# A change to a kernel

A Trainium2 kernel in raw Bass. Each change is traced through the code before it is run; then its result is given, and at the end why.

## The inputs

From the reference program:

~~~python
D_MODEL = 1024
BATCH = 1
SEQ = 256
DEPTH = 1
CHUNK = 64
Q_BLOCK = 128
NORM_EPS = 1e-6
FOX_HEADS = 8
FOX_HEAD_DIM = 64
FOX_WIDTH = FOX_HEADS * FOX_HEAD_DIM
MLA_HEADS = 8
MLA_NOPE_DIM = 64
MLA_ROPE_DIM = 32
MLA_V_DIM = 64
MLA_Q_RANK = 256
MLA_KV_RANK = 128
MLA_QK_DIM = MLA_NOPE_DIM + MLA_ROPE_DIM
MLA_WIDTH = MLA_HEADS * MLA_V_DIM
ROPE_THETA = 10000.0
N_BRANCHES = 2
N_EXPERTS = 32
TOP_K = 4
EXPERT_FF = 1024
SWIGLU_LIMIT = 7.0
SWIGLU_ALPHA = 1.702
EXPERT_BLOCK = 256
IN_SIZES = (FOX_WIDTH, FOX_WIDTH, FOX_WIDTH, FOX_HEADS, MLA_Q_RANK, MLA_KV_RANK + MLA_ROPE_DIM, N_BRANCHES * D_MODEL)
IN_COLS = FOX_WIDTH * 3 + FOX_HEADS + MLA_Q_RANK + MLA_KV_RANK + MLA_ROPE_DIM + N_BRANCHES * D_MODEL
kernel_name = 'hybrid_fox_mla_gated_moe_block'
_drawn_inputs = setup_inputs
def setup_inputs(seed: int = 0) -> dict:
    key = jax.random.key(seed)
    ks = jax.random.split(key, 24)
    f32 = jnp.float32
    L = DEPTH
    def nrm(k, shape, scale):
        return jax.random.normal(k, shape, f32) * scale
    def gain(k, shape):
        return 1.0 + 0.05 * jax.random.normal(k, shape, f32)
    x = jax.random.normal(ks[0], (BATCH, SEQ, D_MODEL), f32)
    offsets = jax.random.randint(ks[1], (BATCH, 1), 0, 8192, dtype=jnp.int32)
    positions = offsets + jnp.arange(SEQ, dtype=jnp.int32)[None, :]
    return {
        'x': x,
        'positions': positions,
        'g_attn_norm': gain(ks[2], (L, D_MODEL)),
        'w_in': nrm(ks[3], (L, D_MODEL, IN_COLS), D_MODEL ** -0.5),
        'b_fgate': 3.0 + 0.5 * jax.random.normal(ks[4], (L, FOX_HEADS), f32),
        'g_q_a': gain(ks[5], (L, MLA_Q_RANK)),
        'w_q_b': nrm(ks[6], (L, MLA_Q_RANK, MLA_HEADS * MLA_QK_DIM), MLA_Q_RANK ** -0.5),
        'g_kv_a': gain(ks[7], (L, MLA_KV_RANK)),
        'w_kv_b': nrm(ks[8], (L, MLA_KV_RANK, MLA_HEADS * (MLA_NOPE_DIM + MLA_V_DIM)), MLA_KV_RANK ** -0.5),
        'w_fox_out': nrm(ks[9], (L, FOX_WIDTH, D_MODEL), FOX_WIDTH ** -0.5),
        'w_mla_out': nrm(ks[10], (L, MLA_WIDTH, D_MODEL), MLA_WIDTH ** -0.5),
        'b_merge': nrm(ks[11], (L, N_BRANCHES, D_MODEL), 0.1),
        'w_o': nrm(ks[12], (L, D_MODEL, D_MODEL), D_MODEL ** -0.5),
        'g_ffn_norm': gain(ks[13], (L, D_MODEL)),
        'w_router': nrm(ks[14], (L, D_MODEL, N_EXPERTS), D_MODEL ** -0.5),
        'b_router': nrm(ks[15], (L, N_EXPERTS), 0.01),
        'w_gu': nrm(ks[16], (L, N_EXPERTS, D_MODEL, 2 * EXPERT_FF), D_MODEL ** -0.5),
        'b_gu': nrm(ks[17], (L, N_EXPERTS, 2 * EXPERT_FF), 0.01),
        'w_down': nrm(ks[18], (L, N_EXPERTS, EXPERT_FF, D_MODEL), EXPERT_FF ** -0.5),
        'b_down': nrm(ks[19], (L, N_EXPERTS, D_MODEL), 0.01),
        'g_final': gain(ks[20], (D_MODEL,)),
    }
def setup_inputs(seed=0):
    import zlib
    import numpy as np
    out = dict(_drawn_inputs(seed))
    spreads = {}
    factors = {'b_gu': 8.0, 'b_down': 8.0}
    for name, (base, spread) in spreads.items():
        noise = np.random.default_rng([zlib.crc32(name.encode()), seed]).standard_normal(out[name].shape)
        drawn = base * np.exp(spread * noise) if base else spread * noise
        out[name] = __import__('jax').numpy.asarray(drawn.astype(out[name].dtype))
    for name, factor in factors.items():
        out[name] = (out[name] * factor).astype(out[name].dtype)
    return out
~~~

## The kernel

This version passes the check below. Parts that the changes do not touch are left out, as marked.

~~~python
from contextlib import ExitStack
import numpy as np
import concourse.bass as bass
from concourse import mybir
F32 = mybir.dt.float32
F32R = mybir.dt.float32r
BF16 = mybir.dt.bfloat16
I32 = mybir.dt.int32
U32 = mybir.dt.uint32
ALU = mybir.AluOpType
ACT = mybir.ActivationFunctionType
AX_X = mybir.AxisListType.X
P = 128
D = 1024
SEQ = 256
TT = SEQ // P
KT = D // P
HEADS = 8
HD = 64
FOX = HEADS * HD
ROPE = 32
HALF = ROPE // 2
QK = HD + ROPE
Q_RANK = 256
KV_RANK = 128
NE = 32
TOPK = 4
FF = 1024
LIMIT = 7.0
ALPHA = 1.702
EPS = 1e-6
THETA = 10000.0
MASKED = -1e30
COL_SMALL = 3 * FOX
N_SMALL = HEADS + Q_RANK + KV_RANK + ROPE
COL_GATE = COL_SMALL + N_SMALL
SLOT = 4096
RING = 8
PRE = 13
PER_E = 6
UNROLL = 4
BODY = UNROLL * PER_E
AHEAD = RING + 2
PRE_RING = 5
SLOT_AT = [3, 8, 9, 4, 0, 1, 2, 5, 6, 7]
SLOT_AT += [SLOT_AT[_q] for _q in (0, 1, 2, 3, 4, 5, 6, 7, 0, 1, 2, 3, 8, 9)]
FEW = 64
TWO_PI = [6.28125, 0.001934051513671875, 1.2509822845458984e-06, 3.1886e-09]
TWO_PI[3] = 2.0 * float(np.pi) - sum(TWO_PI[:3])
MAGIC = 12582912.0
USES = ([(f"xT{i}", i) for i in range(4)] + [("vecT", 7)] + [("small0", 4), ("small1", 5)]
# ... lines 52 to 63 left out
USES += ([(f"fo{i}", i) for i in range(4)] + [(f"mo{i}", 4 + i) for i in range(4)]
         + [(f"o{i}", i) for i in range(4)] + [(f"hT{i}", 4 + i) for i in range(4)]
         + [("rl0", 0), ("rl1", 1), ("pos", 2), ("wT", 3), ("bgT", 4)])
BANK, NTH = {}, {}
_n = [0] * 8
# ... lines 69 to 71 left out
BANK_USES = list(_n)
C_SMALL, C_Q, C_K, C_V, C_QKV, C_G, C_FO, C_MO, C_O = 0, 1, 2, 3, 4, 5, 9, 10, 11
SPLIT = [C_Q, C_K, C_V] + [C_G + _i for _i in range(4)] + [C_FO, C_MO, C_O, C_O + 1]
HALF_OF = {_c: 2 * _i for _i, _c in enumerate(SPLIT)}
HALF_END = (["qk1", "qk3", "qk5", "qk7", 1, "v1"] + [f"gate{_i}" for _i in range(1, 16, 2)]
            + ["fo1", "fo3", "mo1", "mo3", 2, 3, 4, "o3"])
CONSTS = 53
CONSTS_PE = 19
def build(nc, x_in, pos_in, g_attn, w_in, b_fgate, g_q_a, w_q_b, g_kv_a, w_kv_b, w_fox_out, w_mla_out,
          b_merge, w_o, g_ffn, w_router, b_router, w_gu, b_gu, w_down, b_down, g_final, out):
    ctx = ExitStack()
    def sb(name, shape, dt=F32):
        return ctx.enter_context(nc.sbuf_tensor(name, shape, dt))
    def sem(name):
        return ctx.enter_context(nc.semaphore(name))
    with ExitStack() as first:
        def early(name, shape, dt=F32R):
            return first.enter_context(nc.sbuf_tensor(name, shape, dt))
# ... lines 90 to 107 left out
    tiny = sb("tiny", [P, 64])
    zeros = sb("zeros", [1, 512], BF16)
    vecT = sb("vecT", [P, 27])
    bf = sb("bf", [P, HEADS])
# ... lines 112 to 115 left out
    BR = 2 * HEADS
# ... lines 117 to 122 left out
    most = sb("most", [1, 1], I32)
    posm = sb("posm", [P, TT, NE + 2])
    wt = sb("wt", [P, TT, NE + 2])
    def part(off, shape):
        n = int(np.prod(shape))
        v = arena[:, off:off + n]
        if len(shape) == 2:
            return v.rearrange("p (a b) -> p a b", a=shape[0])
        if len(shape) == 3:
            return v.rearrange("p (a b c) -> p a b c", a=shape[0], b=shape[1])
        return v
    hT = part(0, [KT, SEQ])
    gates = part(2048, [2 * KT, SEQ])
    qf = part(6144, [4, SEQ])
    kf = part(7168, [4, SEQ])
    vf = part(8192, [TT, FOX])
    qm = part(9216, [HEADS, SEQ])
    km = part(11264, [HEADS, SEQ])
    vm = part(13312, [TT, FOX])
    ropetmp = part(14336, [4, TT, HEADS * HALF])
    qlT = part(15360, [2, SEQ])
    ckT = part(15872, [SEQ])
    trig = part(16128, [4, TT * 2 * HALF])
    qtok = hn[:, :, 0:768]
    spj = part(9216, [TT, N_SMALL])
    kcat = part(9216 + TT * N_SMALL, [TT, QK])
    vec = part(9216 + TT * N_SMALL + TT * QK, [P])
    bias_q = part(4096, [HEADS // 2, SEQ])
    bias_k = part(5120, [HEADS // 2, SEQ])
    gbig = part(5120, [D])
    extra = [arena[:, 6144 + SLOT * i:6144 + SLOT * (i + 1)] for i in range(2)]
    su = part(0, [TT, P])
    sw = part(256, [TT, P])
    pw = part(512, [SEQ])
    xg = part(1024, [KT, P])
    av = part(4096, [KT, FEW])
    raw = part(2048, [2, 512])
    ysb = part(3072, [D])
    gt = part(15360, [KT, FEW])
    bg_raw = part(14336, [2 * FF])
    spare = sm[:, :, :].rearrange("p a b -> p (a b)")
    wr = spare[:, 512:768].rearrange("p (k e) -> p k e", k=KT)
    bgT = spare[:, 0:512].rearrange("p (e j) -> p e j", e=NE)
    sg = part(15872, [KT, FEW])
    ut = part(14336, [KT, FEW])
    gl = part(14848, [KT, FEW])
    squares = part(2048, [D])
    gfin = gbig
    psum = ctx.enter_context(nc.psum_tensor("psum", [P, 8 * 512], F32))
    bank = [psum[:, 512 * b:512 * b + 512] for b in range(8)]
    def nmax(b, t):
        return tiny[:, 40 + 2 * b + t:41 + 2 * b + t]
    def rsum(b, t):
        return tiny[:, 32 + 2 * b + t:33 + 2 * b + t]
    def ntop(t):
        return tiny[:, 52 + t:53 + t]
    def tsum(t):
        return tiny[:, 44 + t:45 + t]
    def fz(i):
        return fgt[:, i, :]
    square_scratch = part(14336, [512])
    lg = part(2048, [TT, NE])
    top8 = part(2112, [TT, 8])
    topf = part(2128, [TT, 8])
    topw = part(2144, [TT, TOPK])
    chosen = part(2160, [TT, NE])
    hot = part(2240, [TT, TOPK, NE])
    def steps_of(rounds):
        return [(u, r) for u in range(UNROLL) for r in range(rounds)]
    halves = ((0, slice(0, FEW)), (1, slice(FEW, P)))
    gate_bank, up_bank, out_bank, turn_bank = bank[0], bank[1], bank[2], bank[3]
    kv_here = sem("kv_here")
    x_here = [sem(f"x_here{t}") for t in range(TT)]
    vec_here = sem("vec_here")
# ... lines 197 to 226 left out
    prob_ready = sem("prob_ready")
    merged = sem("merged")
    gates_sig = sem("gates_sig")
    top_ready = sem("top_ready")
    top_exp = sem("top_exp")
    sel_ready = sem("sel_ready")
    wt_ready = sem("wt_ready")
    most_ready = sem("most_ready")
    rest_zero = sem("rest_zero")
    bias_ready = sem("bias_ready")
    h_hi = sem("h_hi")
    h_split = sem("h_split")
    w_hi = sem("w_hi")
    w_split = sem("w_split")
    w_used = sem("w_used")
    merged_hi = sem("merged_hi")
    merged_split = sem("merged_split")
    s_ready = sem("s_ready")
    chunk_done = sem("chunk_done")
    gu_part = sem("gu_part")
    y_part = sem("y_part")
    raw_ready = sem("raw_ready")
    turned = sem("turned")
    gate_read = sem("gate_read")
    up_read = sem("up_read")
    g_ready = sem("g_ready")
    sig_ready = sem("sig_ready")
    av_ready = sem("av_ready")
    tr_done = sem("tr_done")
    p_ready = sem("p_ready")
    gather_done = sem("gather_done")
    xg_ready = sem("xg_ready")
    y_ready = sem("y_ready")
    scattered = sem("scattered")
    x_final = sem("x_final")
    x_gained = sem("x_gained")
    rstd_ready = sem("rstd_ready")
    out_ready = [sem(f"out_ready{t}") for t in range(TT)]
    stored = sem("stored")
    def chunk_here(eng, c):
        eng.wait_ge(slot_in[c % PRE_RING], 16 * (c // PRE_RING + 1))
    def half_used(eng, j):
        if isinstance(HALF_END[j], str):
            bank_full(eng, HALF_END[j])
        else:
            eng.wait_ge(w_used, HALF_END[j])
    def half_raw(j):
        c, h = SPLIT[j // 2], j % 2
        if c == C_V:
            return cols(c)[:, 4 * h:4 * h + 4, :]
        if c >= C_O:
            return rows(c)[:, 2 * h:2 * h + 2, :]
        if c >= C_FO:
            return rows(c)[:, :, 512 * h:512 * h + 512]
        return cols(c)[:, :, 256 * h:256 * h + 256]
    def half_split(j):
        k = half_raw(j).shape[1]
        return [w[:, j % 2, :].rearrange("p (k n) -> p k n", k=k) for w in ws]
    def expert_chunk_here(eng, it, p):
        s = SLOT_AT[p]
        before = len([c for c in range(PRE) if c % PRE_RING == s]) + SLOT_AT[:p].count(s)
        eng.wait_ge(slot_in[s], it * (16 * SLOT_AT.count(s)) + 16 * (before + 1))
    def take_bank(eng, name):
        if NTH[name]:
            eng.wait_ge(read[BANK[name]], NTH[name])
    def bank_full(eng, name):
        eng.wait_ge(written[BANK[name]], NTH[name] + 1)
    def was_read(eng, name):
        eng.wait_ge(read[BANK[name]], NTH[name] + 1)
    def chunk(c):
        return ring[:, c % PRE_RING, :]
# ... lines 298 to 300 left out
    def cols(c):
        return chunk(c).rearrange("p (k n) -> p k n", k=KT)
    def rows(c):
        return chunk(c).rearrange("p (k n) -> p k n", k=4)
    def expert_slot(p):
        s = SLOT_AT[p]
        return ring[:, s, :] if s < RING else extra[s - RING]
    def gate_up(p):
        return expert_slot(p).rearrange("p (k n) -> p k n", k=2)
    def down_rows(p):
        return expert_slot(p).rearrange("p (k n) -> p k n", k=4)
# ... lines 312 to 316 left out
    def _(sp):
# ... lines 318 to 321 left out
        def load(c, pairs):
            for dst, src in pairs:
                sp.dma_start(dst, src).then_inc(slot_in[c % PRE_RING], 16)
# ... lines 325 to 333 left out
        def chunk_read(c):
            if c in HALF_OF:
                sp.wait_ge(w_split, HALF_OF[c] + 2)
            else:
                bank_full(sp, {C_SMALL: "small1", C_QKV: "vm1"}[c])
# ... lines 339 to 344 left out
        def load_expert(n, it=None):
            e, k = n // PER_E, n % PER_E
            p = n % BODY
            ee = e if it is None else it * UNROLL + e
            if k < 4:
                src = w_gu_v[:, bass.ds(ee, 1), 2 * k:2 * k + 2, :].rearrange("p a k f -> p (a k) f")
                dst = gate_up(p)
            else:
                src = w_dn_v[:, bass.ds(ee, 1), 4 * (k - 4):4 * (k - 4) + 4, :].rearrange("p a k n -> p (a k) n")
                dst = down_rows(p)
            sp.dma_start(dst, src).then_inc(slot_in[SLOT_AT[p]], 16)
        def last_in_slot(n):
            return next(q for q in range(n - 1, -1, -1) if SLOT_AT[q % BODY] == SLOT_AT[n % BODY])
# ... lines 358 to 366 left out
        turns = (NE * PER_E - AHEAD) // BODY
        with sp.Fori(0, turns) as it:
            for n in range(AHEAD, AHEAD + BODY):
                sp.wait_ge(chunk_done, it * BODY + (last_in_slot(n) + 1))
# ... lines 371 to 380 left out
    def _(pool):
        k = 0
        def step(ins):
            nonlocal k
            k += 1
            ins.then_inc(consts, 1)
            pool.wait_ge(consts, k)
        step(pool.memset(ident[:, :], 0.0))
        step(pool.affine_select(out=ident[:, :], in_=ident[:, :], compare_op=ALU.not_equal, fill=1.0,
                                base=0, pattern=[[-1, P]], channel_multiplier=1))
        step(pool.memset(ones[:, :], 1.0))
        step(pool.affine_select(out=upto[:, :], in_=ones[:, :], compare_op=ALU.is_ge, fill=0.0,
                                base=0, pattern=[[1, P]], channel_multiplier=-1))
        step(pool.affine_select(out=below[:, :], in_=ones[:, :], compare_op=ALU.is_gt, fill=0.0,
                                base=0, pattern=[[1, P]], channel_multiplier=-1))
        step(pool.memset(zeros[:, :], 0.0))
        step(pool.memset(mask[:, :, :], 0.0))
        for b in (0, 2):
# ... lines 399 to 410 left out
        step(pool.iota(iota[:, :], [[1, SEQ]], base=0, channel_multiplier=0,
                       allow_small_or_imprecise_dtypes=True))
        for t in range(TT):
            for i in range(HALF):
                step(pool.memset(trig[:, 0, t * 2 * HALF + i:t * 2 * HALF + i + 1],
                                 float(np.float32(THETA ** (-i / HALF)))))
        step(pool.memset(posm[:, :, NE:NE + 2], -1.0))
        step(pool.memset(wt[:, :, NE:NE + 2], 0.0))
        assert k == CONSTS
        was_read(pool, "cT")
        for h in range(HEADS):
            lo = HD * (h % 2)
# ... lines 423 to 428 left out
        for lo in (NE, 2 * NE):
            pool.memset(ysb[lo:2 * lo, :], 0.0).then_inc(rest_zero, 1)
        bank_full(pool, "rl1")
        for lo in (NE, 2 * NE):
            pool.memset(pw[lo:2 * lo, :], 0.0).then_inc(rest_zero, 1)
    @block.scalar
    def _(act):
# ... lines 436 to 443 left out
        def root_of_mean(t, n):
            act.wait_ge(ms_x, n + 1)
            nc.scalar.activation(tiny[:, 4 + t:5 + t], tiny[:, 2 + t:3 + t], ACT.Sqrt).then_inc(rt_x, 1)
# ... lines 447 to 451 left out
        def evac(name, dst, src, scale=None):
            bank_full(act, name)
            nc.scalar.activation(dst, src, ACT.Copy, **({} if scale is None else {"scale": scale}))\
              .then_inc(read[BANK[name]], 1)
        was_read(act, "vecT")
        for i in (2, 3):
            bank_full(act, f"xT{i}")
# ... lines 459 to 462 left out
        def split_hi(j, pieces=(0, 1)):
            chunk_here(act, SPLIT[j // 2])
            if j >= 2:
                half_used(act, j - 2)
            for i in pieces:
                hi, raw_half = half_split(j)[0], half_raw(j)
                k = hi.shape[1] // 2
                nc.scalar.activation(hi[:, i * k:i * k + k, :], raw_half[:, i * k:i * k + k, :], ACT.Copy)\
                  .then_inc(w_hi, 1)
        for i in range(4):
            was_read(act, f"xT{i}")
        nc.scalar.activation(hs[0][:, :, :], hT[:, :, :], ACT.Copy).then_inc(h_hi, 1)
        split_hi(0)
        split_hi(1)
        was_read(act, "small1")
        for t in range(TT):
            nc.scalar.activation(square_scratch[:, 0:Q_RANK], spj[:, t, 8:8 + Q_RANK], ACT.Square,
# ... lines 480 to 516 left out
        for i in range(2 * HEADS):
# ... lines 518 to 526 left out
            split_hi(7 + (i + 1) // 2, (1 - i % 2,))
        was_read(act, f"gate{2 * HEADS - 1}")
        for i in (0, 2, 1, 3):
            nc.scalar.activation(gates[:, 4 * i:4 * i + 4, :], gates[:, 4 * i:4 * i + 4, :], ACT.Sigmoid)\
# ... lines 531 to 543 left out
        act.dma_start(wr, w_router[0].rearrange("(k p) n -> p k n", p=P)).then_inc(late_here, 16)
        act.dma_start(bg_raw[0:NE, :], b_gu[0]).then_inc(bias_here, 16)
        act.dma_start(ysb[0:NE, :], b_down[0]).then_inc(bias_here, 16)
        split_hi(20)
        split_hi(21)
        for t in range(TT):
            was_read(act, f"o{2 * t}")
            was_read(act, f"o{2 * t + 1}")
            nc.scalar.activation(hn[:, t, :], x[:, t, :], ACT.Square, accum_out=tiny[:, t:t + 1]).then_inc(sq_x, 1)
            root_of_mean(t, 2 + t)
        for i in (1, 3):
            evac(f"hT{i}", hT[:, 2 * i:2 * i + 2, :], bank[4 + i][:, :].rearrange("p (k s) -> p k s", k=2))
        for t in range(TT):
            act.wait_ge(top_ready, t + 1)
            nc.scalar.activation(topw[:, t, :], top8[:, t, 0:TOPK], ACT.Exp, bias=ntop(t),
                                 accum_out=tsum(t)).then_inc(top_exp, 1)
        bank_full(act, "bgT")
        nc.scalar.activation(bgT.rearrange("p e j -> p j e"),
                             bank[4][:, :].rearrange("p (j e) -> p j e", e=NE), ACT.Copy).then_inc(read[4], 1)
        def experts(rounds):
            body = steps_of(rounds)
            m = len(body)
            def take_gather(pair):
                for i, b in ((0, up_bank), (1, turn_bank)):
                    act.wait_ge(gather_done, pair * 2 + (i + 1))
                    nc.scalar.activation(xg[:, 4 * i:4 * i + 4, :], b.rearrange("p (k s) -> p k s", k=4),
                                         ACT.Copy).then_inc(xg_ready, 1)
            act.sem_inc(y_ready, 1)
            take_gather(0)
            with act.Fori(0, NE // UNROLL) as it:
                for i, (u, r) in enumerate(body):
                    n = it * m + i
                    if i % 2:
                        act.wait_ge(tr_done, it * (m // 2) + (i // 2 + 1))
                        nc.scalar.activation(pw, turn_bank[:, 0:SEQ], ACT.Copy).then_inc(p_ready, 1)
                    if r == rounds - 1:
                        act.wait_ge(chunk_done, it * (UNROLL * PER_E) + (u * PER_E + 4))
                    else:
                        act.wait_ge(gu_part, it * (UNROLL * (rounds - 1)) + (u * (rounds - 1) + r + 1))
                    for j, b in ((0, gate_bank), (1, up_bank)):
                        nc.scalar.activation(raw[:, j, :], b, ACT.Copy).then_inc(raw_ready, 1)
                    act.wait_ge(g_ready, n + 1)
                    nc.scalar.activation(sg, gt, ACT.Sigmoid, scale=ALPHA).then_inc(sig_ready, 1)
                    if i % 2:
                        take_gather(it * (m // 2) + (i // 2 + 1))
                    if r == rounds - 1:
                        act.wait_ge(chunk_done, it * (UNROLL * PER_E) + (u * PER_E + 6))
                    else:
                        act.wait_ge(y_part, it * (UNROLL * (rounds - 1)) + (u * (rounds - 1) + r + 1))
                    for c, lanes in halves:
                        nc.scalar.activation(ysb[halves[i % 2][1], c * 512:c * 512 + 512], out_bank[lanes, :],
                                             ACT.Copy).then_inc(y_ready, 1)
        act.wait_ge(xn_ready, 4)
        act.dma_start(gfin, g_final.rearrange("(a d) -> a d", a=1).to_broadcast([P, D])).then_inc(gfin_here, 16)
        act.wait_ge(most_ready, 1)
        n_most = act.value_load(most[0:1, 0:1], min_val=0, max_val=SEQ)
        with act.If(n_most <= FEW):
            experts(1)
        with act.Else():
            experts(SEQ // FEW)
        nc.scalar.activation(tiny[:, 56:57], tiny[:, 4:5], ACT.Sqrt).then_inc(act_step, 1)
        for t in range(TT):
            act.wait_ge(x_final, t + 1)
            nc.scalar.activation(squares, x[:, t, :], ACT.Square, accum_out=tiny[:, t:t + 1]).then_inc(sq_x, 1)
            act.wait_ge(sq_x, t + 5)
        root_of_mean(0, 4)
        root_of_mean(1, 5)
        for t in range(TT):
            act.wait_ge(x_gained, t + 1)
            act.wait_ge(rstd_ready, t + 1)
            nc.scalar.activation(hn[:, t, 512:1024], hn[:, t, 512:1024], ACT.Copy, scale=tiny[:, 6 + t:7 + t])\
              .then_inc(out_ready[t], 1)
    @block.vector
    def _(dve):
        n = [0]
        def step(ins):
            n[0] += 1
            ins.then_inc(dve_step, 1)
            dve.wait_ge(dve_step, n[0])
        def mean_square(t, n):
            dve.wait_ge(sq_x, n + 1)
            nc.vector.tensor_scalar(tiny[:, 2 + t:3 + t], tiny[:, t:t + 1], 1.0 / D, EPS, ALU.mult, ALU.add)\
              .then_inc(ms_x, 1)
        def rsqrt(t, n):
            dve.wait_ge(rt_x, n + 1)
            step(nc.vector.reciprocal(tiny[:, 6 + t:7 + t], tiny[:, 4 + t:5 + t]))
        for t in range(TT):
            mean_square(t, t)
        for t in range(TT):
            rsqrt(t, t)
            nc.vector.tensor_scalar(hn[:, t, :], x[:, t, :], tiny[:, 6 + t:7 + t], None, ALU.mult)\
              .then_inc(xn_ready, 1)
        bank_full(dve, "vecT")
        nc.vector.tensor_copy(vecT[:, :], bank[7][:, 0:27]).then_inc(read[7], 1)
        was_read(dve, "vecT")
        for i in (0, 1):
            bank_full(dve, f"xT{i}")
# ... lines 641 to 645 left out
        def rest(out, whole, hi):
            return nc.vector.tensor_tensor(out, whole, hi.bitcast(F32), ALU.subtract)
        def split_lo(j):
            split_lo_piece(j, 0)
            split_lo_piece(j, 1)
        def split_lo_piece(j, i, part=None):
            dve.wait_ge(w_hi, 2 * j + (i + 1))
            hi, lo = half_split(j)
            k, n = hi.shape[1] // 2, hi.shape[2]
            at = slice(0, n) if part is None else slice(part * (n // 2), (part + 1) * (n // 2))
            ins = rest(lo[:, i * k:i * k + k, at], half_raw(j)[:, i * k:i * k + k, at], hi[:, i * k:i * k + k, at])
            if i == 1 and part != 0:
                ins.then_inc(w_split, 1)
# ... lines 659 to 683 left out
        for t in range(TT):
            bank_full(dve, f"small{t}")
            nc.vector.tensor_copy(spj[:, t, :], bank[4 + t][:, 0:N_SMALL]).then_inc(read[4 + t], 1)
        was_read(dve, "small0")
        was_read(dve, "small1")
        for t in range(TT):
            step(nc.vector.tensor_tensor(logf[:, t, :], spj[:, t, 0:HEADS], bf[:, :], ALU.add))
# ... lines 691 to 715 left out
        step(nc.vector.scalar_tensor_tensor(out=lf, in0=lf, scalar=0.0, in1=fz(4), op0=ALU.min,
                                            op1=ALU.subtract))
# ... lines 718 to 743 left out
        for t in range(TT):
            was_read(dve, f"qb{t}")
            was_read(dve, f"qc{t}")
        for t in range(TT):
            qh = qtok[:, t, :].rearrange("p (h c) -> p h c", h=HEADS)
# ... lines 749 to 759 left out
        def qm_copy(i):
            bank_full(dve, f"qmT{i}")
            nc.vector.tensor_copy(qm[0:QK, 2 * i:2 * i + 2, :],
                                  bank[6 + i % 2][0:QK, :].rearrange("p (h s) -> p h s", h=2))\
              .then_inc(read[6 + i % 2], 1)
        for i in range(4):
            qm_copy(i)
        def softmax_max(i):
            b = i % 2
            bank_full(dve, f"sc{i}")
            if i >= 2:
                dve.wait_ge(written[BANK[f"pT{i - 2}"]], NTH[f"pT{i - 2}"] + 1)
            nc.vector.scalar_tensor_tensor(out=sm[:, b, :], in0=bank[b][:, 0:3 * P],
                                           scalar=(HD if i < HEADS else QK) ** -0.5, in1=mask[:, i // HEADS, :],
                                           op0=ALU.mult, op1=ALU.add).then_inc(read[b], 1)
            was_read(dve, f"sc{i}")
            step(nc.vector.tensor_reduce(nmax(b, 0), sm[:, b, 0:P], AX_X, ALU.max, negate=True))
            nc.vector.tensor_reduce(nmax(b, 1), sm[:, b, P:3 * P], AX_X, ALU.max, negate=True).then_inc(max_ready, 1)
        def softmax_norm(i):
            b = i % 2
            dve.wait_ge(exp_ready, 2 * i + 2)
            step(nc.vector.reciprocal(tiny[:, 36 + 2 * b:38 + 2 * b], tiny[:, 32 + 2 * b:34 + 2 * b]))
            nc.vector.tensor_scalar(sm[:, b, 0:P], sm[:, b, 0:P], tiny[:, 36 + 2 * b:37 + 2 * b], None,
                                    ALU.mult).then_inc(prob_ready, 1)
            nc.vector.tensor_scalar(sm[:, b, P:3 * P], sm[:, b, P:3 * P], tiny[:, 37 + 2 * b:38 + 2 * b], None,
                                    ALU.mult).then_inc(prob_ready, 1)
        def probs_out(i):
            b = i % 2
            bank_full(dve, f"pT{i}")
            nc.vector.tensor_copy(pT[:, b, :], bank[4 + b][:, 0:3 * P]).then_inc(read[4 + b], 1)
        def heads_out(pair):
            bank_full(dve, f"pv{pair}")
            o = bank[6 + pair % 2][:, 0:SEQ]
            step(nc.vector.tensor_copy(ys[0][:, pair, :], o))
            rest(ys[1][:, pair, :], o, ys[0][:, pair, :]).then_inc(read[6 + pair % 2], 1)
# ... lines 795 to 813 left out
        for i in range(4):
            dve.wait_ge(gates_sig, 4)
            bank_full(dve, f"mo{i}")
            nc.vector.tensor_tensor(g4(8 + 2 * i), bank[4 + i][:, :], g4(8 + 2 * i), ALU.mult).then_inc(read[4 + i], 1)
            was_read(dve, f"mo{i}")
            was_read(dve, f"fo{i}")
            nc.vector.tensor_tensor(g4(2 * i), g4(2 * i), g4(8 + 2 * i), ALU.add).then_inc(merged, 1)
            if i % 2:
# ... lines 822 to 841 left out
            nc.vector.tensor_copy(hT[:, 2 * i:2 * i + 2, :], bank[4 + i][:, :].rearrange("p (k s) -> p k s", k=2))\
              .then_inc(read[4 + i], 1)
        for t in range(TT):
            bank_full(dve, f"rl{t}")
            nc.vector.tensor_tensor(lg[:, t, :], bank[t][:, 0:NE], brt[:, :], ALU.add).then_inc(read[t], 1)
            was_read(dve, f"rl{t}")
            step(nc.vector.max(top8[:, t, :], lg[:, t, :]))
            nc.vector.tensor_scalar(ntop(t), top8[:, t, 0:1], -1.0, None, ALU.mult).then_inc(top_ready, 1)
            step(nc.vector.max_index(topi[:, t, :], top8[:, t, :], lg[:, t, :]))
            step(nc.vector.tensor_copy(topf[:, t, :], topi[:, t, :]))
            step(nc.vector.tensor_tensor(hot[:, t, :, :], iota[:, None, 0:NE].to_broadcast([P, TOPK, NE]),
                                         topf[:, t, 0:TOPK, None].to_broadcast([P, TOPK, NE]), ALU.is_equal))
            nc.vector.tensor_reduce(chosen[:, t, :], hot[:, t, :, :].rearrange("p k e -> p e k"), AX_X, ALU.add)\
              .then_inc(sel_ready, 1)
        dve.wait_ge(top_exp, TT)
        step(nc.vector.reciprocal(tiny[:, 46:48], tiny[:, 44:46]))
        for t in range(TT):
            step(nc.vector.tensor_scalar(topw[:, t, :], topw[:, t, :], tiny[:, 46 + t:47 + t], None, ALU.mult))
            step(nc.vector.tensor_tensor(hot[:, t, :, :], hot[:, t, :, :],
                                         topw[:, t, :, None].to_broadcast([P, TOPK, NE]), ALU.mult))
            nc.vector.tensor_reduce(wt[:, t, 0:NE], hot[:, t, :, :].rearrange("p k e -> p e k"), AX_X, ALU.add)\
              .then_inc(wt_ready, 1)
        bank_full(dve, "pos")
        nc.vector.reduce_max(tiny[0:1, 48:49], bank[2][0:1, 64:96], AX_X).then_inc(dve_step, 1)
        n[0] += 1
        for t in range(TT):
            ins = nc.vector.scalar_tensor_tensor(out=posm[:, t, 0:NE], in0=bank[2][:, 32 * t:32 * t + 32], scalar=1.0,
                                                 in1=chosen[:, t, :], op0=ALU.add, op1=ALU.mult)
            if t < TT - 1:
                step(ins)
            else:
                ins.then_inc(read[2], 1)
        was_read(dve, "pos")
        nc.vector.tensor_copy(most[:, :], tiny[0:1, 48:49]).then_inc(most_ready, 1)
        step(nc.vector.tensor_scalar(posm[:, :, 0:NE], posm[:, :, 0:NE], -1.0, None, ALU.add))
        dve.wait_ge(wt_ready, TT)
        bank_full(dve, "wT")
        nc.vector.tensor_copy(pw[0:NE, :], bank[3][0:NE, 0:SEQ]).then_inc(read[3], 1)
        was_read(dve, "wT")
        dve.sem_inc(p_ready, 1)
        was_read(dve, "bgT")
        dve.wait_ge(most_ready, 1)
        n_most = dve.value_load(most[0:1, 0:1], min_val=0, max_val=SEQ)
        def experts(rounds):
            body = steps_of(rounds)
            m = len(body)
            k = [0]
            def own(it, ins):
                k[0] += 1
                ins.then_inc(moe_step, 1)
                dve.wait_ge(moe_step, it * (2 * m) + k[0])
            def slots(it, i):
                for h in range(2):
                    u, r = (i + h) // rounds, (i + h) % rounds
                    e = bass.ds(u if it is None else it * UNROLL + u, 1)
                    at = iota[:, r * FEW:r * FEW + FEW]
                    for t in range(TT):
                        nc.vector.tensor_scalar(su[:, t, halves[h][1]], at, posm[:, t, e], None,
                                                ALU.is_equal).then_inc(s_ready, 1)
                        nc.vector.tensor_scalar(sw[:, t, halves[h][1]], at, posm[:, t, e], wt[:, t, e],
                                                ALU.is_equal, ALU.mult).then_inc(s_ready, 1)
            dve.sem_inc(gate_read, 1)
            dve.sem_inc(up_read, 1)
            slots(None, 0)
            turned_view = [b.rearrange("p (c s) -> p c s", c=KT) for b in (turn_bank, gate_bank)]
            with dve.Fori(0, NE // UNROLL) as it:
                for i, (u, r) in enumerate(body):
                    n_step = it * m + i
                    if i % 2:
                        dve.wait_ge(tr_done, it * (m // 2) + (i // 2 + 1))
                        slots(it, i + 1)
                    def bias(j):
                        return bgT[:, bass.ds(it * UNROLL + u, 1), j:j + KT].rearrange("p a j -> p (a j)")\
                            [:, :, None].to_broadcast([P, KT, FEW])
                    dve.wait_ge(turned, n_step * 2 + 1)
                    nc.vector.tensor_tensor(gt, turned_view[0], bias(0), ALU.add).then_inc(gate_read, 1)
                    dve.wait_ge(gate_read, n_step + 2)
                    nc.vector.tensor_scalar(gt, gt, LIMIT, None, ALU.min).then_inc(g_ready, 1)
                    dve.wait_ge(turned, n_step * 2 + 2)
                    nc.vector.tensor_tensor(ut, turned_view[1], bias(KT), ALU.add).then_inc(up_read, 1)
                    dve.wait_ge(up_read, n_step + 2)
                    own(it, nc.vector.tensor_scalar(ut, ut, LIMIT, -LIMIT, ALU.min, ALU.max))
                    dve.wait_ge(sig_ready, n_step + 1)
                    own(it, nc.vector.tensor_tensor(gl, gt, sg, ALU.mult))
                    nc.vector.scalar_tensor_tensor(out=av, in0=ut, scalar=1.0, in1=gl, op0=ALU.add,
                                                   op1=ALU.mult).then_inc(av_ready, 1)
                    dve.wait_ge(av_ready, n_step + 1)
            assert k[0] == 2 * m
        def residual(t):
            step(nc.vector.tensor_tensor(x[:, t, 0:512], bank[4 + 2 * t][:, :], x[:, t, 0:512], ALU.add))
            nc.vector.tensor_tensor(x[:, t, 512:1024], bank[5 + 2 * t][:, :], x[:, t, 512:1024], ALU.add)\
              .then_inc(x_final, 1)
            dve.wait_ge(x_final, t + 1)
        def gained(t):
            nc.vector.tensor_tensor(hn[:, t, :], x[:, t, :], gfin, ALU.mult).then_inc(x_gained, 1)
        def run(rounds):
            experts(rounds)
            dve.wait_ge(scattered, NE * rounds + 1)
            residual(0)
            dve.wait_ge(gfin_here, 16)
            gained(0)
            dve.wait_ge(scattered, NE * rounds + 2)
            residual(1)
        with dve.If(n_most <= FEW):
            run(1)
        with dve.Else():
            run(SEQ // FEW)
        mean_square(0, 4)
        gained(1)
        mean_square(1, 5)
        for t in range(TT):
            dve.wait_ge(rt_x, t + 5)
            nc.vector.reciprocal(tiny[:, 6 + t:7 + t], tiny[:, 4 + t:5 + t]).then_inc(rstd_ready, 1)
            dve.wait_ge(rstd_ready, t + 1)
            dve.wait_ge(x_gained, t + 1)
            nc.vector.tensor_scalar(hn[:, t, 0:512], hn[:, t, 0:512], tiny[:, 6 + t:7 + t], None, ALU.mult)\
              .then_inc(out_ready[t], 1)
    @block.tensor
    def _(pe):
        def mm(o, lhsT, rhs, start=True, stop=True):
            return nc.tensor.matmul(o, lhsT, rhs, start=start, stop=stop, skip_group_check=True)
        def split(parts, *at):
            return [part[at] for part in parts]
        def mm_split(o, lhsT, rhs, start, stop):
            mm(o, lhsT[0], rhs[0], start, False)
            mm(o, lhsT[0], rhs[1], False, False)
            return mm(o, lhsT[1], rhs[0], False, stop)
        def filled(name, ins):
            ins.then_inc(written[BANK[name]], 1)
        def to_features(prefix, banks, norm):
            for t in range(TT):
                pe.wait_ge(xn_ready, norm * TT + t + 1)
                for i in range(4):
                    if t == 0:
                        take_bank(pe, f"{prefix}{i}")
                    for k in (2 * i, 2 * i + 1):
                        ins = nc.tensor.transpose(bank[banks + i][:, (k % 2) * SEQ + t * P:(k % 2) * SEQ + t * P + P],
                                                  hn[:, t, k * P:k * P + P], ident[:, :])
                    if t == TT - 1:
                        filled(f"{prefix}{i}", ins)
# ... lines 982 to 985 left out
        for i in range(4):
            was_read(pe, f"xT{i}")
        chunk_here(pe, C_SMALL)
        for t in range(TT):
            for k in range(KT):
                ins = mm(bank[4 + t][:, 0:N_SMALL], hT[:, k, t * P:t * P + P], wsm[:, k, :], k == 0, k == KT - 1)
            filled(f"small{t}", ins)
        every = slice(None)
        def columns(o, i, first_half):
            j = first_half + i // 2
            pe.wait_ge(w_split, j + 1)
            for k in range(KT):
                ins = mm_split(o, split(half_split(j), every, k, slice((i % 2) * P, (i % 2) * P + P)),
                               split(hs, every, k), k == 0, k == KT - 1)
            return ins
# ... lines 1001 to 1019 left out
        for lo in (0, HD):
            mm(bank[2][lo:lo + BR, 0:P], logf2[:, 0, :], upto[:, :])
            mm(bank[2][lo:lo + BR, P:SEQ], logf2[:, 0, :], ones[:, :], True, False)
            ins = mm(bank[2][lo:lo + BR, P:SEQ], logf2[:, 1, :], upto[:, :], False, True)
        filled("cT", ins)
        pe.wait_ge(lat_ready, 4)
# ... lines 1026 to 1039 left out
        filled("kpT", ins)
        was_read(pe, "qlT")
        chunk_here(pe, C_QKV)
        for t in range(TT):
            for name, b, lo, w in ((f"qb{t}", 2 * t, 0, 512), (f"qc{t}", 2 * t + 1, 512, 256)):
                take_bank(pe, name)
                for r in range(2):
                    ins = mm(bank[b][:, 0:w], qlT[:, r, t * P:t * P + P], wqb[:, r, lo:lo + w], r == 0, r == 1)
                filled(name, ins)
        was_read(pe, "ckT")
        pe.wait_ge(kv_here, 16)
        for i in range(4):
            take_bank(pe, f"kn{i}")
            for h in (2 * i, 2 * i + 1):
                ins = mm(bank[4 + i][HD * (h % 2):HD * (h % 2) + HD, 0:SEQ], wkvb[:, h, 0:HD], ckT)
            filled(f"kn{i}", ins)
        for t in range(TT):
            take_bank(pe, f"vm{t}")
            filled(f"vm{t}", mm(bank[4 + t].rearrange("p (h c) -> p h c", h=HEADS), ckT[:, t * P:t * P + P],
                                wkvb[:, :, HD:2 * HD]))
        pe.wait_ge(q_roped, TT)
# ... lines 1061 to 1067 left out
        def scores(i):
            b, h = i % 2, i % HEADS
            take_bank(pe, f"sc{i}")
            for t in range(TT):
                o = bank[b][:, t * P:t * P + (t + 1) * P]
                tq, tk = slice(t * P, t * P + P), slice(0, (t + 1) * P)
                if i < HEADS:
                    lo = HD * (h % 2)
                    hd, r = slice(lo, lo + HD), slice(lo, lo + BR)
                    mm(o, qf[hd, h // 2, tq], kf[hd, h // 2, tk], True, False)
                    pe.wait_ge(bias_ready, 2 * h + 2)
                    ins = mm(o, bias_q[r, h // 2, tq], bias_k[r, h // 2, tk], False, True)
                else:
                    ins = mm(o, qm[0:QK, h, tq], km[0:QK, h, tk])
            filled(f"sc{i}", ins)
        def turn_probs(i):
            b = i % 2
            pe.wait_ge(prob_ready, 2 * i + 2)
            take_bank(pe, f"pT{i}")
            for c in range(3):
                ins = nc.tensor.transpose(bank[4 + b][:, c * P:c * P + P], sm[:, b, c * P:c * P + P], ident[:, :])
            filled(f"pT{i}", ins)
        def gate_tile(i):
            take_bank(pe, f"gate{i}")
            filled(f"gate{i}", columns(bank[2 + i % 2][:, 0:SEQ], i, HALF_OF[C_G]))
        def mix_values(pair):
            v = vf if 2 * pair < HEADS else vm
            was_read(pe, f"pT{2 * pair}")
            was_read(pe, f"pT{2 * pair + 1}")
            take_bank(pe, f"pv{pair}")
            o = bank[6 + pair % 2]
            for k, q, p in ((0, slice(0, SEQ), slice(0, SEQ)), (1, slice(P, SEQ), slice(SEQ, 3 * P))):
                for b in range(2):
                    c = ((2 * pair) % HEADS + b) * HD
                    ins = mm(o[HD * b:HD * b + HD, q], v[:, k, c:c + HD], pT[:, b, p], k == 0, k == 1)
            filled(f"pv{pair}", ins)
        for name in ("qk6", "qk7", "v1", "cT", "vm1", "qmT3", "kn3", "kpT"):
            was_read(pe, name)
        for i in range(2 * HEADS + 1):
            if i < 2 * HEADS:
# ... lines 1108 to 1114 left out
        for tag, c, b0, first in (("fo", C_FO, 0, 0), ("mo", C_MO, 4, HEADS // 2)):
            was_read(pe, f"pv{first + HEADS // 2 - 2}")
            was_read(pe, f"pv{first + HEADS // 2 - 1}")
            for i in range(4):
                half = HALF_OF[c] + i // 2
# ... lines 1120 to 1126 left out
                                       split(ys, every, first + k), k == 0, k == 3)
                filled(f"{tag}{i}", ins)
        for part in range(4):
            half = HALF_OF[C_O] + part
            pe.wait_ge(merged_split, part + 1)
            pe.wait_ge(w_split, half + 1)
            for i in range(4):
                t, c = i // 2, (i % 2) * 512
                if part == 0:
                    take_bank(pe, f"o{i}")
                for k in range(2):
                    ins = mm_split(bank[i][:, :], split(hs, every, 2 * part + k, slice(t * P, t * P + P)),
                                   split(half_split(half), every, k, slice(c, c + 512)),
                                   part + k == 0, 2 * part + k == KT - 1)
                if part == 3:
                    filled(f"o{i}", ins)
            if part < 3:
                ins.then_inc(w_used, 1)
        to_features("hT", 4, 1)
        for i in range(4):
            was_read(pe, f"hT{i}")
        pe.wait_ge(late_here, 48)
        for t in range(TT):
            take_bank(pe, f"rl{t}")
            for k in range(KT):
                ins = mm(bank[t][:, 0:NE], hT[:, k, t * P:t * P + P], wr[:, k, :], k == 0, k == KT - 1)
            filled(f"rl{t}", ins)
        pe.wait_ge(bias_here, 32)
        take_bank(pe, "bgT")
        for j in range(2 * FF // P):
            tile = KT * (j // KT) + 4 * (j % 2) + (j % KT) // 2
            ins = nc.tensor.transpose(bank[4][:, NE * j:NE * j + NE], bg_raw[0:NE, tile * P:tile * P + P],
                                      ident[0:NE, 0:NE])
        filled("bgT", ins)
        was_read(pe, "bgT")
        for b in range(4, 8):
            mm(bank[b][:, :], zeros[:, 0:P], zeros[:, :], True, False)
        pe.wait_ge(rest_zero, 4)
        pe.wait_ge(sel_ready, TT)
        take_bank(pe, "pos")
        mm(bank[2][:, 0:NE], below[:, :], chosen[:, 0, :])
        mm(bank[2][:, NE:2 * NE], ones[:, :], chosen[:, 0, :], True, False)
        mm(bank[2][:, NE:2 * NE], below[:, :], chosen[:, 1, :], False, True)
        mm(bank[2][0:1, 64:96], ones[:, 0:1], chosen[:, 0, :], True, False)
        filled("pos", mm(bank[2][0:1, 64:96], ones[:, 0:1], chosen[:, 1, :], False, True))
        pe.wait_ge(wt_ready, TT)
        take_bank(pe, "wT")
        for t in range(TT):
            ins = nc.tensor.transpose(bank[3][0:NE, t * P:t * P + P], wt[:, t, 0:NE], ident[:, :])
        filled("wT", ins)
        pe.wait_ge(most_ready, 1)
        n_most = pe.value_load(most[0:1, 0:1], min_val=0, max_val=SEQ)
        def experts(rounds):
            body = steps_of(rounds)
            m = len(body)
            def gather(pair, i):
                pe.wait_ge(s_ready, pair * 8 + 8)
                b = (up_bank, turn_bank)[i]
                for k in range(4):
                    f = (4 * i + k) * P
                    for t in range(TT):
                        ins = mm(b[:, k * P:k * P + P], hn[:, t, f:f + P], su[:, t, :], t == 0, t == TT - 1)
                ins.then_inc(gather_done, 1)
            def scatter(it, i, t):
                pe.wait_ge(y_ready, it * (2 * m) + (2 * i + 1))
                pe.wait_ge(p_ready, it * (m // 2) + (i // 2 + 1))
                for half in range(2):
                    ins = mm(bank[4 + 2 * t + half], pw[:, t * P:t * P + P],
                             ysb[:, half * 512:half * 512 + 512], False, False)
                ins.then_inc(scattered, 1)
            gather(0, 0)
            gather(0, 1)
            with pe.Fori(0, NE // UNROLL) as it:
                for i, (u, r) in enumerate(body):
                    n = it * m + i
                    own = halves[i % 2][1]
                    last = r == rounds - 1
                    if i % 2 == 0:
                        pe.wait_ge(xg_ready, it * m + (i + 2))
                    pe.wait_ge(up_read, n + 1)
                    if i % 2 == 0:
                        pe.wait_ge(gate_read, n + 1)
                    for ch in range(4):
                        if r == 0:
                            expert_chunk_here(pe, it, u * PER_E + ch)
                        for k in range(2):
                            f = 2 * ch + k
                            for j, b in ((0, gate_bank), (1, up_bank)):
                                for c, lanes in halves:
                                    ins = mm(b[lanes, :], xg[:, f, own],
                                             gate_up(u * PER_E + ch)[:, k, j * FF + c * 512:j * FF + c * 512 + 512],
                                             f == 0, f == KT - 1)
                        if last:
# ... lines 1220 to 1224 left out
                            for t in range(TT):
                                ins = nc.tensor.transpose(turn_bank[:, t * P:t * P + P], sw[:, t, :], ident[:, :])
                            ins.then_inc(tr_done, 1)
                    if i % 2 == 0:
                        scatter(it, i, 0)
                    if i % 2:
                        pe.wait_ge(p_ready, it * (m // 2) + (i // 2 + 2))
                    for j, b in ((0, turn_bank), (1, gate_bank)):
                        pe.wait_ge(raw_ready, n * 2 + (j + 1))
                        for c in range(4):
                            ins = nc.tensor.transpose(b[:, c * P:c * P + P], raw[:, j, c * P:c * P + P], ident[:, :])
                        ins.then_inc(turned, 1)
                    if i % 2 == 0:
                        scatter(it, i, 1)
                    if i % 2:
                        gather(it * (m // 2) + (i // 2 + 1), 0)
                        pe.wait_ge(gate_read, n + 2)
                        gather(it * (m // 2) + (i // 2 + 1), 1)
                    pe.wait_ge(av_ready, n + 1)
                    pe.wait_ge(y_ready, it * (2 * m) + (2 * i + 1))
                    for half in range(2):
                        if r == 0:
                            expert_chunk_here(pe, it, u * PER_E + 4 + half)
                        for j in range(4):
                            for c, lanes in halves:
                                ins = mm(out_bank[lanes, :], av[:, 2 * j + half, :],
                                         down_rows(u * PER_E + 4 + half)[:, j, c * 512:c * 512 + 512],
                                         half == 0 and j == 0, half == 1 and j == 3)
                        if last:
                            ins.then_inc(chunk_done, 1)
                        elif half:
                            ins.then_inc(y_part, 1)
            for t in range(TT):
                scatter(NE // UNROLL, 0, t)
        with pe.If(n_most <= FEW):
            experts(1)
        with pe.Else():
            experts(SEQ // FEW)
    ctx.close()
_INS = ["x", "positions", "g_attn_norm", "w_in", "b_fgate", "g_q_a", "w_q_b", "g_kv_a", "w_kv_b", "w_fox_out",
        "w_mla_out", "b_merge", "w_o", "g_ffn_norm", "w_router", "b_router", "w_gu", "b_gu", "w_down", "b_down",
        "g_final"]
def kernel(**inputs):
    import numpy as _np
    import concourse.bacc as _bacc
    from concourse import mybir as _mybir
    from concourse.bass_utils import run_bass_kernel_spmd as _run
    nc = _bacc.Bacc("TRN2", target_bir_lowering=False, num_devices=1, dynamic_dma_scratch_size=1024)
    arrays, args = {}, []
    for name in _INS:
        a = _np.ascontiguousarray(inputs[name])
        arrays[f"in_{name}"] = a
        args.append(nc.dram_tensor(f"in_{name}", a.shape, _mybir.dt.from_np(a.dtype), kind="ExternalInput").ap())
    args.append(nc.dram_tensor("out_0", (1, 256, 1024), _mybir.dt.float32, kind="ExternalOutput").ap())
    build(nc, *args)
    r = _run(nc, [arrays], core_ids=[0])
    return r.results[0]["out_0"]
~~~

## The check

Each version is built for the chip and then run in the instruction-level simulator with its race detector on. The run must end, and the outputs must be finite and agree with the reference within bounds. A version can fail by a data race, a semaphore race, a deadlock, NaN or inf, wrong values, a read of memory that it has not written, or a refusal by the build. The simulator fills memory that was never written with NaN and refuses most reads of bytes that still belong to an earlier tile.

## Change 1, to the kernel above

~~~diff
--- before.py
+++ after.py
@@ -597,7 +597,7 @@
         act.dma_start(gfin, g_final.rearrange("(a d) -> a d", a=1).to_broadcast([P, D])).then_inc(gfin_here, 16)
         act.wait_ge(most_ready, 1)
         n_most = act.value_load(most[0:1, 0:1], min_val=0, max_val=SEQ)
-        with act.If(n_most <= FEW):
+        with act.If(n_most <= 1):
             experts(1)
         with act.Else():
             experts(SEQ // FEW)
@@ -942,7 +942,7 @@
             gained(0)
             dve.wait_ge(scattered, NE * rounds + 2)
             residual(1)
-        with dve.If(n_most <= FEW):
+        with dve.If(n_most <= 1):
             run(1)
         with dve.Else():
             run(SEQ // FEW)
@@ -1158,10 +1158,6 @@
             ins = nc.tensor.transpose(bank[4][:, NE * j:NE * j + NE], bg_raw[0:NE, tile * P:tile * P + P],
                                       ident[0:NE, 0:NE])
         filled("bgT", ins)
-        was_read(pe, "bgT")
-        for b in range(4, 8):
-            mm(bank[b][:, :], zeros[:, 0:P], zeros[:, :], True, False)
-        pe.wait_ge(rest_zero, 4)
         pe.wait_ge(sel_ready, TT)
         take_bank(pe, "pos")
         mm(bank[2][:, 0:NE], below[:, :], chosen[:, 0, :])
@@ -1174,6 +1170,10 @@
         for t in range(TT):
             ins = nc.tensor.transpose(bank[3][0:NE, t * P:t * P + P], wt[:, t, 0:NE], ident[:, :])
         filled("wT", ins)
+        was_read(pe, "bgT")
+        for b in range(4, 8):
+            mm(bank[b][:, :], zeros[:, 0:P], zeros[:, :], True, False)
+        pe.wait_ge(rest_zero, 4)
         pe.wait_ge(most_ready, 1)
         n_most = pe.value_load(most[0:1, 0:1], min_val=0, max_val=SEQ)
         def experts(rounds):
@@ -1256,7 +1256,7 @@
                             ins.then_inc(y_part, 1)
             for t in range(TT):
                 scatter(NE // UNROLL, 0, t)
-        with pe.If(n_most <= FEW):
+        with pe.If(n_most <= 1):
             experts(1)
         with pe.Else():
             experts(SEQ // FEW)
~~~

### Trace

1. The hunks, in order.
- ScalarE: the branch test becomes `n_most <= 1`. It selects `experts(1)` or `experts(4)`.
- VectorE: the same test, for `run(1)` or `run(4)`.
- TensorE: `was_read(pe, "bgT")`, the four zero matmuls into banks 4 to 7 and `pe.wait_ge(rest_zero, 4)` leave their place before the `pos` matmuls. This touches `read[4]`, `rest_zero` and banks 4 to 7.
- TensorE: the same block returns after `filled("wT", ins)`, which is bank 3.
- TensorE: the same branch change.

2. Which branch runs? 256 tokens times 4 picks over 32 experts gives a mean of 32, so `most` is at least 32. All three engines take the Else branch with rounds = 4 and m = 16. No printed SP line reads `most`. SP waits on `chunk_done`, which rises only under `last`, 6 per expert in either branch.

3. Do `pos` and `wT` need the removed waits? `pos` reads `below`, `ones` and `chosen`, behind `sel_ready` and `take_bank(pe, "pos")`. `wT` reads `wt` behind `wt_ready` and `take_bank(pe, "wT")`. The Pool memsets write `ysb` = `part(3072)` and `pw` = `part(512)`. `chosen` is at 2160 to 2223, and `wt` is its own tensor. The ranges are disjoint.

4. Are the zero matmuls still ordered? `was_read(pe, "bgT")` covers bank 4, and the earlier `was_read(pe, f"hT{i}")` loop covers banks 5 to 7. ScalarE's `bgT` copy waits on `top_ready` and `bank_full`, not on `pos` or `wT`, so no cycle forms. The next writers are the `scatter` matmuls, and the Trainium skill, page "PSUM — Partial Sum Buffer", states that matmuls start and complete in program order. The readers wait on `scattered`. `rest_zero` is still awaited before the first `scatter` reads `pw` and `ysb`.

5. Does VectorE's `pw[0:NE]` copy meet Pool's `pw` memsets? Pool writes partitions 32 to 127 and VectorE writes 0 to 31, so they share no bytes.

6. Semaphore counts for rounds = 4.
- `gu_part`: 3 per expert. ScalarE waits 1, 2, 3 at u=0, then 4 at u=1, r=0. The last value is 7·12 + 9 + 3 = 96 = 32·3. The increment sits in left-out lines 1220 to 1224.
- `y_part`: `elif half` gives one per non-last step, and the wait uses the same formula.
- `chunk_done`: ScalarE waits 4 and 6 at i=3, and 190 and 192 at the last expert.
- `y_ready`: starts at 1, plus 2 per step. TensorE at step n waits 2n+1. The final `scatter(8, 0, t)` waits 8·32+1 = 257 = 1 + 256.
- `p_ready`: starts at 1, plus 64. The final wait is 65.
- `scattered`: 2 per even step gives 128, and the tail gives 129 and 130. `NE * rounds + 1` is 129.
- `s_ready`: 8 + 64·8 = 520, and the last `gather` (pair 64) waits 520.
- `moe_step`: `it * 32 + k`, two per step.
All close.

7. Indices in `slots`. i=1 calls `slots(it, 2)`: u=0, r=2 and 3, so `iota` columns 128 to 255, inside SEQ. i=15 calls `slots(it, 16)`: u=4, r=0 and 1, the next expert. At it=7, e = 32, one of the padding columns set to -1.0 and 0.0. An empty round yields zero `su`, zero `xg`, a finite bias-only output and zero `pw` rows.

8. Is the weight slot safe over four rounds? `expert_chunk_here` runs at r == 0 only. SP reloads only after `chunk_done`, given under `last`, and the earlier rounds' matmuls precede that one in order.

9. New case: at r > 0 no chunk wait exists. Can TensorE overwrite a bank that is still being read?
- `up_bank`: `up_read >= n+1` follows `turned`, which follows `raw_ready`. On even steps `xg_ready` covers the gather copy.
- `gate_bank`: VectorE's read of `turned_view[1]` increments `up_read`.
- `turn_bank`: the `sw` transpose on odd steps is partly left out. Its earlier readers are the `gate_read` add of step n-1, which precedes `up_read`, and ScalarE's gather copy and `pw` copy.
- `out_bank`: `y_ready >= 2n+1`.
None of these waits depends on `r`.

10. SBUF reuse. `ysb` half 0 is rewritten at even step n after `y_part` or `chunk_done` of step n, which completes after both scatters of that step. `xg` is rewritten after `gather_done`, which follows step n's gate matmuls. `su` and `sw` are rewritten after `tr_done`, later than the previous gather. `raw` waits on `gu_part`, after step n-1's transposes. `pw` waits on `tr_done`, after the scatters of step n-1.

11. Weighing. No printed line shows a fault: the moved block keeps its waits, and the four-round counts balance. The riskiest new access is ScalarE's read of `gate_bank` and `up_bank` on non-last rounds, closed by `act.wait_ge(gu_part, ...)`, whose increment is left out. The forecast is a pass.

Verdict before the run: it passes the check (chance of passing: 80 in 100).

### Result

The version deadlocked.

~~~text
DeadlockException: Deadlock detected!
simulate(): machine quiescent with 8 timeline(s) still parked — deadlock:
  Core 0: DVE waits for an instruction of its own.
  The program has branches, so an instruction said to be still to come may never run.
  Core 0: DVE is stuck at I-2839 (TensorTensor, kernel.py:932): dve_step (Sem134) is 102 and must be >= 104. DVE I-2844 (TensorTensor, kernel.py:931) would add 1, but comes 3 instructions after this wait, on the same engine.
  Core 0: ACT is stuck at I-1246 (Activation, kernel.py:607): x_final (Sem191) is 0 and must be >= 1. DVE I-2839 (TensorTensor, kernel.py:932) would add 1, but DVE is stuck at it; 1 more instruction would add to it.
  Core 0: PL is stuck at I-6296 (EventSemaphore, just after kernel.py:433): barrier_Pool_Activation_PE_DVE_SP_gather (Sem96) is 1 and must be >= 4. SP I-6293 (Drain, just after kernel.py:378) would add 1, but comes 3 instructions after I-339, where SP is stuck; 2 more instructions would add to it.
  Core 0: SP is stuck at I-339 (DMACopy, kernel.py:378): out_ready0 (Sem194) is 0 and must be >= 2. ACT I-1257 (Activation, kernel.py:614) would add 1, but comes 7 instructions after I-1246, where ACT is stuck; 1 more instruction would add to it.
  Core 0: PE is stuck at I-6290 (EventSemaphore, just after kernel.py:962): barrier_Pool_Activation_PE_DVE_SP_release (Sem97) is 0 and must be >= 1. PL I-6297 (EventSemaphore) would add 4, but comes 1 instruction 
~~~

## Trying a fix

DVE is at line 932, the second add of `residual(0)`: `dve_step` is 102, needs 104. `step` fixes its wait when the code is built, from `n[0]`, and `run(1)` and `run(SEQ // FEW)` are both built. With 101 before the branch, the two adds of `run(1)` take counts 102 and 103, so the first add of the Else arm waits for 104. That arm alone runs, and its add brings 102. Line 931, `residual(1)`, stands behind the wait. ACT then lacks `x_final`, SP `out_ready0`; the PL and PE barrier entries follow, the last cut off. `dve.If(n_most <= 1)` exposed this by choosing the Else arm. The repair can start both arms from one count. `own` already has a fresh `k` per call, so only `n[0]` needs this.

~~~diff
--- before.py
+++ after.py
@@ -943,7 +943,9 @@
             dve.wait_ge(scattered, NE * rounds + 2)
             residual(1)
+        steps_before = n[0]
         with dve.If(n_most <= 1):
             run(1)
         with dve.Else():
+            n[0] = steps_before
             run(SEQ // FEW)
         mean_square(0, 4)
~~~

The Else arm now waits for 102 and then 103, the values its own adds produce, and both arms leave `n[0]` equal; no later printed VectorE line calls `step`. The four-round loops had already finished, since VectorE passed its wait for `scattered` 129. What remains is a fault hidden in the tail or in the values: empty rounds should add zero through `pw`, and the tail is the same as before. A pass is likely. Chance of passing: 93 in 100.

The patched version passed the check.

The pass confirms that the `step` waits in `residual(0)` and `residual(1)` are now met in the Else arm, and that the moved zero matmuls and the four-round path hold in the check; the patched version was not run on a chip. It cures the fault, adds no order and keeps the whole change. The run does not test filled later rounds, since rounds 1 to 3 have no tokens here, nor the `run(1)` arm. No other printed counter needs mending.

## Why change 1 failed

The rule comes from the code: `n[0]` is a Python counter that advances for every traced call, while the semaphore advances only for instructions that run. A wait target taken from such a counter, with no increments added to make up for the arms that do not run, is right in one arm only if it leaves out their counts.

The kernel before the change has the same lines. It was protected because `n_most <= FEW` selected the If arm on these inputs, and that arm is traced first.

A chip would hang too (not run). The Trainium skill, page "Debugging Trainium Hangs", lists unsatisfiable semaphore waits as a cause of hangs.

The trace in hindsight. Step 2 rightly found that "All three engines take the Else branch". Step 6 then counted semaphores and ended with "All close." Its numbers recount correctly, and the message shows PE already at the final barrier, past the expert loop. The list omitted `dve_step`.

The step read `NE * rounds + 1` inside `run` but did not open `residual(0)` on the next line, so the source of that helper's wait values went unchecked.

The printed code showed it. `k = [0]` is created inside `experts`, so the wait targets for `moe_step` restart for each traced branch. `n = [0]` sits outside `run`, so the two `step` calls of `run(1)` shift both `step` targets in `run(SEQ // FEW)` by 2. That offset follows without knowing the value 101.

Step 11 is therefore false where it says "No printed line shows a fault", and its claim that "the four-round counts balance" fails for `dve_step`. The patched version bears out the counts that step 6 did list.

To carry over. When a change makes the other arm of an `If`/`Else` run, open every helper called in that arm and check where its wait values come from. A Python counter shared by both arms also counts the increments of the arm that does not run.
